# A change to a kernel

A Trainium2 kernel in Tile. Each change is traced through the code before it is run; then its result is given, and at the end why.

## The inputs

From the reference program:

~~~python
D_MODEL = 2048
BATCH = 1
SEQ = 1024
DEPTH = 1
D_MIX = D_MODEL
D_GMLP = D_MIX // 2
D_LRU = D_MIX - D_GMLP
CHUNK = 128
GMLP_HEAD_DIM = 128
N_GMLP_HEADS = D_GMLP // GMLP_HEAD_DIM
LRU_BLOCK = 128
N_LRU_BLOCKS = D_LRU // LRU_BLOCK
CONV_WIDTH = 4
LRU_C = 8.0
D_PLE = 256
EPS = 1e-6
D_IN_PROJ = 3 * D_GMLP + 2 * D_LRU
kernel_name = "hymba_gmlp_rglru_sandwich_ple"
_first_inputs = setup_inputs
_narrow_inputs = setup_inputs
~~~

The reference program's inputs, by name, type and shape:

~~~text
x: float32 [1, 1024, 2048]
p: float32 [1, 1, 1024, 256]
pre_g: float32 [1, 2048]
w_in: float32 [1, 2048, 5120]
gmlp_ln_g: float32 [1, 1024]
gmlp_ln_b: float32 [1, 1024]
gmlp_ws: float32 [1, 8, 128, 128]
gmlp_bs: float32 [1, 8, 128]
conv_w: float32 [1, 4, 1, 1024]
conv_b: float32 [1, 1024]
w_a: float32 [1, 8, 128, 128]
b_a: float32 [1, 8, 128]
w_x: float32 [1, 8, 128, 128]
b_x: float32 [1, 8, 128]
lam: float32 [1, 1024]
gmlp_out_g: float32 [1, 1024]
lru_out_g: float32 [1, 1024]
w_out: float32 [1, 2048, 2048]
post_g: float32 [1, 2048]
w_pe: float32 [1, 256, 2048]
w_pg: float32 [1, 2048, 2048]
~~~

## The kernel

This version passes the check below. Parts that the changes do not touch are left out, as marked.

~~~python
from contextlib import ExitStack
import concourse.bass as bass
import concourse.tile as tile
from concourse import mybir
from concourse.masks import make_identity
from concourse._compat import with_exitstack
F32 = mybir.dt.float32
F32R = mybir.dt.float32r
AF = mybir.ActivationFunctionType
ALU = mybir.AluOpType
P = 128
T = 1024
D = 2048
TH = 512
NH = 8
NC = 4
EPS = 1e-6
N_RAW = 5
N_HL = 3
N_ACT = 32
N_LD = 4
N_H = 8
_COLS = [("pre_g", 16), ("ln_g", 8), ("ln_b", 8), ("conv_w", 32), ("conv_b", 8), ("b_a", 8),
         ("b_x", 8), ("lam", 8), ("gmlp_out_g", 8), ("lru_out_g", 8), ("post_g", 16)]
_OFF = {}
_n = 0
for _name, _w in _COLS:
    _OFF[_name] = _n
    _n += _w
# ... lines 30 to 38 stand in the diff
def block_kernel(ctx: ExitStack, tc: tile.TileContext, xq, pT, w_v, w_l1, w_l2, w_u1, w_u2, w_o1, w_o2, w_g1,
                 w_g2, w_e, wsT, w_ax, cols, bs, outq):
    nc = tc.nc
    cpool = ctx.enter_context(tc.tile_pool(name="const", bufs=1))
    pool = ctx.enter_context(tc.tile_pool(name="work", bufs=1))
    zp = ctx.enter_context(tc.tile_pool(name="zp", bufs=8, space=bass.MemoryType.PSUM))
    dpool = ctx.enter_context(tc.tile_pool(name="spill", bufs=1, space=bass.MemoryType.DRAM))
    HALF = [slice(0, TH), slice(TH, T)]
    load, store = nc.sync, nc.scalar
    def dram(name, *shape):
        return dpool.tile(list(shape), F32, name=name)
    def quarters(name):
# ... lines 51 to 57 stand in the diff
    ones_r = cpool.tile([P, P], F32R, name="ones_r")
    ones = ones_r.bitcast(F32)
    ident = cpool.tile([P, P], F32, name="ident")
    def col(name, i):
        o = _OFF[name] + i
        return cv[:, o:o + 1]
    def t_raw():
        return pool.tile([P, T], F32, tag="raw", bufs=N_RAW, name="w_raw")
    def t_act(name, dtype=F32, shape=(P, 2, TH)):
        return pool.tile(list(shape), dtype, tag="act", bufs=N_ACT, name=name)
    def t_ld(name, shape=(P, 2, TH), dtype=F32):
        return pool.tile(list(shape), dtype, tag="ld", bufs=N_LD, name=name)
    def t_h(name):
        return pool.tile([P, TH], F32, tag="h", bufs=N_H, name=name)
    def psum(name="z"):
        return zp.tile([P, TH], F32, tag="z", name=name)
    def sub(out, a, b, engine=None):
        (engine or nc.vector).tensor_tensor(out=out, in0=a, in1=b, op=ALU.subtract)
    def add(out, a, b, engine=None):
        (engine or nc.vector).tensor_tensor(out=out, in0=a, in1=b, op=ALU.add)
    def mul(out, a, b, engine=None):
        (engine or nc.vector).tensor_tensor(out=out, in0=a, in1=b, op=ALU.mult)
    def copy(out, src):
        nc.scalar.activation(out=out, in_=src, func=AF.Copy)
    def split(hi, lo, src):
        copy(hi, src)
        sub(lo, src, hi.bitcast(F32))
# ... lines 85 to 94 left out
        ps = psum("g")
# ... lines 96 to 103 left out
    def spread(src, dst):
# ... lines 105 to 108 left out
        for r in (hi, lo):
            dgs.append(pool.tile([P, 4, P], F32R, tag="h", bufs=N_H, name="diag"))
# ... lines 111 to 113 left out
        ps = psum("g")
# ... lines 115 to 118 left out
    def add_sq(acc, src, first, tmp=None):
        if first:
            nc.scalar.activation(out=acc, in_=src, func=AF.Square)
        else:
            tmp = t_h("sq") if tmp is None else tmp
            nc.scalar.activation(out=tmp, in_=src, func=AF.Square)
            add(acc, acc, tmp, nc.gpsimd)
    smalls = {}
    def norm(accs, n, s, j, wait):
        yield wait
        small = cpool.tile([P, 4], F32, tag="small", bufs=4, name="small")
        smalls[j] = small
        rms_small(accs, n, small)
        yield 1
# ... lines 133 to 139 stand in the diff
            tc.add_manual_dep(ins.ins, marks[-1].ins.name,
                              mybir.DependencyInfo(mybir.DependencyClass.Sync, mybir.DependencyReason.DATA),
                              reason="load_late")
    def spawn(task):
        wait(task, [0, task])
    def wait(task, entry):
        n = next(task, None)
        if n is not None:
            entry[0] = n
            tasks.append(entry)
    def tick():
        for entry in tasks[:]:
            entry[0] -= 1
            if entry[0] <= 0 and entry in tasks:
                tasks.remove(entry)
                wait(entry[1], entry)
    def has(d, j):
        while j not in d:
            assert tasks, j
            print("forced", j, len(marks))
            tick()
        return d[j]
# ... lines 162 to 168 stand in the diff
        while n < len(steps):
            for m in range(0 if n == 0 else n + W_AHEAD, n + W_AHEAD + 1):
                if m < len(steps):
# ... lines 172 to 182 stand in the diff
            if steps[n].post is not None:
                steps[n].post()
            n += 1
        while tasks:
            tick()
    def weights(src, start=False):
        raw = t_raw()
        if start:
            for c in HALF:
                load.dma_start(out=raw[:, c], in_=src[:, c])
        else:
            load.dma_start(out=raw, in_=src)
        return raw
    def heads(raw, start=False):
        hl = pool.tile([P, 2, T], F32R, tag="hl", bufs=N_HL, name="w_hl")
        for c in HALF if start else (slice(0, T),):
# ... lines 199 to 208 stand in the diff
            self.made[v, c] = a
        def again(self, d, c):
            t = t_ld("t")
            load_late(t, d[c])
            return t
# ... lines 214 to 239 stand in the diff
                self.put("T4", c, x21)
        def calls(self, v, cs):
            return [lambda v=v, c=c: self.make(v, c) for c in cs]
# ... lines 243 to 249 stand in the diff
            m = 8 // self.n
            def mm(hl):
                pss = get()
                for i in range(m):
                    kp = j * m + i
                    a = [x[:, kp % 2] for x in self.acts.made[v, kp // 2]]
                    for n, (w, x) in enumerate(((0, 0), (1, 0), (0, 1))):
                        for u, ps in enumerate(pss):
                            o = (i * self.n + u) * P
                            ins = nc.tensor.matmul(ps, lhsT=hl[:, w, o:o + P], rhs=a[x],
# ... lines 260 to 263 left out
            return Step(prep, mm, (lambda: [f() for f in post]) if post else None,
                        self.acts.calls(v, range(j * m // 2, (j * m + m + 1) // 2)))
        def bank(self):
            pss = []
            def get():
                if not pss:
                    pss.extend(psum() for _ in range(self.n))
                return pss
# ... lines 272 to 355 stand in the diff
        def p2(self, u, ps):
            self.t[u] = t_h("c11")
            copy(self.t[u], ps)
        def p1(self, u, ps):
            t = self.t[u]
            add(t, t, ps)
            self.done(self.at + u, t)
        def put(self, k, u, ps):
            t = t_h(k)
            copy(t, ps)
            store.dma_start(out=self.d[self.at + u][k], in_=t)
        def u2(self, u, ps):
            self.put("u2", u, ps)
        def u4(self, u, ps):
            self.put("u4", u, ps)
    class Last2:
        def __init__(self, d, at, n, done):
            self.d, self.at, self.n, self.done, self.t = d, at, n, done, {}
        def load(self):
            for u in range(self.n):
                for k in ("u4", "u2"):
                    self.t[u, k] = t_h(k)
                    load_late(self.t[u, k], self.d[self.at + u][k])
        def p7(self, u, ps):
            t = t_h("c22")
            add(t, self.t[u, "u4"], ps)
            self.done(self.at + u, 3, t)
        def p74(self, u, ps):
            t = self.t[u, "u2"]
            add(t, t, ps)
            self.done(self.at + u, 2, t)
        def p3(self, u, ps):
# ... lines 388 to 394 stand in the diff
    store.dma_start(out=cv, in_=cols)
    make_identity(nc, ident)
    nc.vector.tensor_scalar(out=ones_r, in0=ident, scalar1=0.0, scalar2=1.0, op0=ALU.mult, op1=ALU.add)
    cs = cpool.tile([P, 8], F32, name="cs")
    ncs = cpool.tile([P, 8], F32, name="ncs")
    def softplus8():
# ... lines 401 to 447 left out
    def v_pass(j, n):
        pss = []
        def mm(i, c, hl, a):
            if not pss:
                pss.extend(psum() for _ in range(4))
            for e in range(2):
                for m, (x, w) in enumerate(((0, 0), (0, 1), (1, 0))):
                    for b, ps in enumerate(pss):
                        ins = nc.tensor.matmul(ps, lhsT=a[x][:, e, b * P:(b + 1) * P],
                                               rhs=hl[:, w, e * TH:(e + 1) * TH],
                                               start=(i, c, e, m) == (0, 0, 0, 0),
                                               stop=(i, c, e, m) == (1, NC - 1, 1, 2))
                        if (e, m, b) == (0, 0, 0):
                            marks.append(ins)
        def out(b):
            has(rb, j)
            t = t_h("v")
            nc.scalar.activation(out=t, in_=pss[b], func=AF.Gelu_apprx_tanh, scale=smalls[j][:, b:b + 1])
            nc.vector.bn_stats(out=st[:, 4 * j + b, n], in_=t)
            store.dma_start(out=v_d[4 * j + b][:, n], in_=t)
# ... lines 468 to 471 left out
        for i, c in order:
            first = (j, n, i, c) == (0, 0, 0, 0)
            a = []
            def acts(i=i, c=c, a=a):
# ... lines 476 to 481 left out
                elif j == 0:
                    load_x(2 * i + 1, c)
            def post(i=i, c=c):
                if (i, c) == order[-1]:
                    if n == 0:
                        spawn(norm([accx[j][:, 0], accx[j][:, 1]], D, rb, j, 1))
                    spawn(finish())
# ... lines 489 to 496 stand in the diff
        x = xr.pop((q, c))
        for e in range(2):
            nc.vector.scalar_tensor_tensor(out=t[:, e], in0=x[:, e],
                                           scalar=col("pre_g", 8 * (q // 2) + 2 * c + e),
# ... lines 501 to 517 stand in the diff
        ws = t_ld("ws", (P, NH, P))
        load_late(ws, wsT)
        for h in range(NH):
            nc.gpsimd.affine_select(out=ws[:, h], in_=ws[:, h], compare_op=ALU.is_ge, fill=0.0,
                                    base=0, pattern=[[1, P]], channel_multiplier=-1)
        mb = t_ld("mb", (P, NH, P))
        load_late(mb, bs.broadcast_to([P, NH * P]).rearrange("p (h t) -> p h t", h=NH))
# ... lines 525 to 546 left out
        for j in range(2):
            for h in range(NH):
# ... lines 549 to 553 left out
                m = t_h("m")
                nc.vector.scalar_tensor_tensor(
                    out=m.rearrange("p (c t) -> p c t", c=4), in0=ps.rearrange("p (c t) -> p c t", c=4),
                    scalar=col("ln_g", h), in1=mb[:, h].unsqueeze(1).broadcast_to([P, 4, P]),
                    op0=ALU.mult, op1=ALU.add)
# ... lines 559 to 567 stand in the diff
    class Lru:
        def __init__(self, b):
            self.b = b
        def load(self):
            b = self.b
            if b == 0:
                new_acc("b")
            self.xb, self.g = t_act("xb"), t_act("gb")
            load_late(self.xb[:, 0], l_d[b]["c11"])
            load_late(self.xb[:, 1], l_d[b]["u4"])
            load_late(self.g[:, 0], l_d[b]["u2"])
            wg = cpool.tile([P, 2 * P], F32, tag="wg", bufs=1, name="wg")
            load_late(wg, w_ax[b])
            self.wgs = cpool.tile([P, 2, 2 * P], F32R, tag="wgs", bufs=1, name="wgs")
            split(self.wgs[:, 0], self.wgs[:, 1], wg)
        def p7(self, u, ps):
            add(self.g[:, 1], self.xb[:, 1], ps)
        def p74(self, u, ps):
            add(self.g[:, 0], self.g[:, 0], ps)
        def p3(self, u, ps):
            add(self.xb[:, 1], self.xb[:, 1], ps)
            spawn(self.rest())
        def rest(self):
            b, g = self.b, self.g.rearrange("p a b -> p (a b)")
            xb = self.xb.rearrange("p a b -> p (a b)")
            xc = t_act("xc", shape=(P, T))
            cw = [col("conv_w", 4 * b + j) for j in range(4)]
            nc.vector.tensor_scalar(out=xc, in0=xb, scalar1=cw[3], scalar2=col("conv_b", b),
                                    op0=ALU.mult, op1=ALU.add)
            for j in (2, 1, 0):
                n = 3 - j
                nc.vector.scalar_tensor_tensor(out=xc[:, n:], in0=xb[:, :T - n], scalar=cw[j],
# ... lines 600 to 606 stand in the diff
                pss = [psum("g") for _ in HALF]
                for m, (w, x) in enumerate(((wh, xch), (wh, xcl), (wl, xch))):
                    for ps, s in zip(pss, HALF):
                        nc.tensor.matmul(ps, lhsT=w, rhs=x[:, s], start=m == 0, stop=m == 2)
                for ps, s in zip(pss, HALF):
                    nc.scalar.activation(out=dst[:, s], in_=ps, func=AF.Sigmoid, bias=col(bias, b))
            th, q = t_act("th", shape=(P, T)), t_act("q", shape=(P, T))
# ... lines 614 to 628 left out
            if b == NH - 1:
                for j, c in enumerate(HALF):
                    spawn(norm([acc["b"][:, c]], D // 2, s_b, j, 2))
    s_b, s_a, s_o = {}, {}, {}
    def put_u(h, k):
        def f(u, ps):
            t = t_h(k)
            copy(t, ps)
            store.dma_start(out=u_d[h][k], in_=t)
        return f
# ... lines 639 to 663 stand in the diff
            mul(g, g, u)
            mul(m, m, g)
# ... lines 666 to 700 stand in the diff
        normed.add((q, c))
        load_late(t, y_d[q][c])
        i, j = q // 2, q % 2
        s = has(s_b if i else s_a, j)
        for e in range(2):
            nc.vector.scalar_tensor_tensor(out=t[:, e], in0=t[:, e],
                                           scalar=col("lru_out_g" if i else "gmlp_out_g", 2 * c + e),
                                           in1=s, op0=ALU.mult, op1=ALU.mult)
# ... lines 709 to 740 stand in the diff
            t = t_ld("p")
# ... lines 742 to 816 stand in the diff
    import concourse.bacc as bacc
    from concourse.bass_utils import run_bass_kernel_spmd
    f = {k: np.asarray(v) for k, v in inputs.items()}
    def units(n1, n2, k1, k2, sizes):
        tiles = []
        at = 0
        for n in sizes:
# ... lines 824 to 836 left out
    u, v, ga, xb, gb = (w_in[:, 1024 * i:1024 * (i + 1)] for i in range(5))
# ... lines 838 to 841 left out
    o_n = (w_out[:, :1024], w_out[:, 1024:], 0, 1024)
    g_n = (w_pg[:, :1024], w_pg[:, 1024:], 0, 1024)
    cols = {
# ... lines 845 to 850 left out
        "b_x": f["b_x"][0].T,
        "lam": f["lam"][0].reshape(8, P).T,
        "gmlp_out_g": f["gmlp_out_g"][0].reshape(8, P).T,
        "lru_out_g": f["lru_out_g"][0].reshape(8, P).T,
        "post_g": f["post_g"][0].reshape(16, P).T,
    }
    arrays = {
# ... lines 858 to 872 stand in the diff
        "bs": f["gmlp_bs"][0].reshape(1, NH * P),
    }
    arrays = {k: np.ascontiguousarray(v) for k, v in arrays.items()}
    nc = bacc.Bacc("TRN2", target_bir_lowering=False, num_devices=1, dynamic_dma_scratch_size=1024)
    args = [nc.dram_tensor(k, v.shape, mybir.dt.from_np(v.dtype), kind="ExternalInput").ap()
            for k, v in arrays.items()]
    args.append(nc.dram_tensor("outq", (4, NH, P, TH), F32, kind="ExternalOutput").ap())
# ... lines 880 to 884 left out
~~~

## The check

Each version is built for the chip and then run in the instruction-level simulator with its race detector on. The run must end, and the outputs must be finite and agree with the reference within bounds. A version can fail by a data race, a semaphore race, a deadlock, NaN or inf, wrong values, a read of memory that it has not written, or a refusal by the build. The simulator fills memory that was never written with NaN and refuses most reads of bytes that still belong to an earlier tile. Tile gives a tile its slot at its first write; tiles of one tag take their slots in the order in which the code first writes them, while other ready work may be reordered; a deadlock over slots is found when the kernel is built. The race detector takes semaphore waits and drains, with what follows from them, as order. Queue order serves between TensorE's matmuls and transposes, except in the row-tile case below; on another engine it does not order a compute instruction's write after an earlier compute instruction's read, whatever the distance. It also counts as data races, when nothing orders them, two engines on one PSUM bank and 32-partition quadrant, reads included; two matmuls from different row tiles of one tiling mode into one bank and quadrant; and two Pool instructions in which different Q7 cores both read or both write the same 16 partitions, the cores being counted from each operand's start partition. A wait on an engine's compute instruction covers its earlier compute instructions. Most reads of SBUF or PSUM bytes last written under another tensor's name are refused, padding included.

## Change 1, to the kernel above

~~~diff
--- before.py
+++ after.py
@@ -30,9 +30,11 @@
 NCOL = _n
 TWOS = (2, 2, 2, 2)
 ONES = (1,) * 8
-SET2 = (2, 1, 1, 1, 1, 2)
-SET2_END = (2, 1, 1, 1, 1, 1, 1)
 PAIRS = ((2, 2), (2, 2))
+SETS = ((2, 2), (1,), (1,), (2,))
+SET1 = (2, 2, 1, 1, 2)
+B1 = (2, 2, 2, 1, 1)
+B2 = (2, 1, 1, 2, 2)
 W_AHEAD = 2
 A_AHEAD = 3
 @with_exitstack
@@ -51,7 +53,6 @@
         return [[dram(f"{name}{q}_{c}", P, 2, TH) for c in range(NC)] for q in range(4)]
     xn_d, y_d, yn_d, o_d, h_d = (quarters(n) for n in ("xn", "y", "yn", "o", "h"))
     m_d = [[dram(f"m{h}_{j}", P, TH) for j in range(2)] for h in range(NH)]
-    pe_d = [dram(f"pe{u}", P, 4, TH) for u in range(NH)]
     def parts(name, n, names):
         return [{k: dram(f"{name}{u}_{k}", P, TH) for k in names} for u in range(n)]
     cv = cpool.tile([P, NCOL], F32, name="cv")
@@ -133,7 +134,7 @@
         dst = pool.tile([P, TH], F32, tag="s", bufs=4, name="s")
         yield from spread(small, dst)
         s[j] = dst
-    marks, steps, tasks = [], [], []
+    marks, steps, tasks, early = [], [], [], {}
     def load_late(out, src):
         ins = load.dma_start(out=out, in_=src)
         if marks:
@@ -162,7 +163,7 @@
     class Step:
         def __init__(self, prep, mm, post=None, acts=()):
             self.prep, self.mm, self.post, self.acts = prep, mm, post, list(acts)
-            self.hl, self.now, self.lead = None, [], A_AHEAD
+            self.hl = None
             steps.append(self)
     def issue():
         n = 0
@@ -172,11 +173,10 @@
                     steps[m].hl = steps[m].prep()
             tick()
             for m in range(n, min(n + A_AHEAD + 1, len(steps))):
-                if m - n <= steps[m].lead:
-                    for f in steps[m].acts:
-                        f()
-                    steps[m].acts = ()
-            for f in steps[n].now:
+                for f in steps[m].acts:
+                    f()
+                steps[m].acts = ()
+            for f in early.get(n, ()):
                 f()
             steps[n].mm(steps[n].hl)
             steps[n].hl = None
@@ -199,10 +199,10 @@
             split(hl[:, 0, c], hl[:, 1, c], raw[:, c])
         return hl
     class Acts:
-        def __init__(self, name, fetch, t2_d=None, t1_d=None, made_t=False):
-            self.fetch, self.made, self.made_t = fetch, {}, made_t
-            self.t2_d = t2_d or [dram(f"{name}t2_{c}", P, 2, TH) for c in range(NC)]
-            self.t1_d = t1_d
+        def __init__(self, name, fetch, t_d=None, made_t=False, wide=None, apart=False):
+            self.fetch, self.made, self.made_t, self.apart = fetch, {}, made_t, apart
+            self.wide, self.keep_t1 = wide or t_ld, True
+            self.t1_d, self.t2_d = t_d or [[dram(f"{name}t{n}_{c}", P, 2, TH) for c in range(NC)] for n in (1, 2)]
         def put(self, v, c, src):
             a = t_act("a" + v + "h", F32R), t_act("a" + v + "l", F32R)
             split(a[0], a[1], src)
@@ -214,26 +214,27 @@
         def make(self, v, c):
             if (v, c) in self.made:
                 return
-            if v in ("11", "21"):
-                self.put(v, c, self.fetch({"11": 0, "21": 2}[v], c))
+            if v in ("11", "12", "21") or v == "22" and self.apart:
+                self.put(v, c, self.fetch({"11": 0, "12": 1, "21": 2, "22": 3}[v], c))
+            elif v in ("T1", "T2") and self.made_t:
+                self.put(v, c, self.again(self.t2_d if v == "T2" else self.t1_d, c))
             elif v in ("T1", "T2"):
-                if self.made_t:
-                    self.put(v, c, self.again(self.t2_d if v == "T2" else self.t1_d, c))
-                    return
-                x11, x12 = self.fetch(0, c), self.fetch(1, c)
+                x11, x12 = self.fetch(0, c), self.fetch(1, c, self.wide)
                 sub(x11, x12, x11)
-                x22 = self.fetch(3, c)
-                sub(x22, x22, x11)
-                store.dma_start(out=self.t2_d[c], in_=x22)
-                self.put("T2", c, x22)
-                if self.t1_d is not None:
+                x22 = self.fetch(3, c, self.wide)
+                t2 = t_ld("t2")
+                sub(t2, x22, x11)
+                store.dma_start(out=self.t2_d[c], in_=t2)
+                self.put("T2", c, t2)
+                if self.keep_t1:
                     store.dma_start(out=self.t1_d[c], in_=x11)
                 self.put("T1", c, x11)
             elif v in ("T3", "22"):
                 x12, x22 = self.fetch(1, c), self.fetch(3, c)
                 sub(x12, x22, x12)
                 self.put("T3", c, x12)
-                self.put("22", c, x22)
+                if not self.apart:
+                    self.put("22", c, x22)
             else:
                 x21, t2 = self.fetch(2, c), self.again(self.t2_d, c)
                 sub(x21, x21, t2)
@@ -243,7 +244,7 @@
     class Group:
         def __init__(self, w, n, acts):
             self.w, self.n, self.acts = w, n, acts
-            self.raws = {}
+            self.raws, self.keep, self.s_d = {}, False, None
         def raw(self, q, j):
             return weights(self.w[j, q])
         def step(self, get, v, j, prep, fresh=True, post=None):
@@ -272,84 +273,134 @@
             return get
         def each(self, f, get, last):
             return [lambda u=u: f(u, get()[u]) for u in range(self.n)] if last else []
-        def set1a(self, p1, p2):
+        def set1a(self, p2):
             tiles, end = range(self.n), self.n - 1
             pb = self.bank()
-            self.pa = self.bank()
             for j in tiles:
                 self.step(pb, "21", j, lambda j=j: heads(self.raw(1, j)), True, self.each(p2, pb, j == end))
+        def set1b(self, p1):
+            tiles, end = range(self.n), self.n - 1
+            self.pa = self.bank()
+            def prep(j):
+                raw = self.raw(0, j)
+                if self.keep:
+                    self.raws[0, j] = raw
+                return heads(raw)
             for j in tiles:
-                self.step(self.pa, "11", j, lambda j=j: heads(self.raw(0, j)), True,
+                self.step(self.pa, "11", j, lambda j=j: prep(j), True,
                           self.each(p1, self.pa, j == end))
-        def set1b(self, u2, u4):
-            tiles, end, s1 = range(self.n), self.n - 1, {}
-            def prep_t2(j):
-                a21, a22, a11 = self.raw(2, j), self.raw(3, j), self.raw(0, j)
+        def set1c(self, u2):
+            tiles, end = range(self.n), self.n - 1
+            def prep(j):
+                a11 = self.raws.pop((0, j)) if self.keep else self.raw(0, j)
+                a21, a22 = self.raw(2, j), self.raw(3, j)
                 add(a21, a21, a22)
                 sub(a22, a21, a11)
-                s1[j] = a21
+                if self.s_d is None:
+                    self.raws["s1", j] = a21
+                else:
+                    store.dma_start(out=self.s_d[j], in_=a21)
                 return heads(a22)
             for j in tiles:
-                self.step(self.pa, "T2", j, lambda j=j: prep_t2(j), False, self.each(u2, self.pa, j == end))
+                self.step(self.pa, "T2", j, lambda j=j: prep(j), False, self.each(u2, self.pa, j == end))
+        def set1d(self, u4):
+            tiles, end = range(self.n), self.n - 1
+            def prep(j):
+                return heads(self.raws.pop(("s1", j)) if self.s_d is None else weights(self.s_d[j]))
             for j in tiles:
-                self.step(self.pa, "T1", j, lambda j=j: heads(s1.pop(j)), False,
-                          self.each(u4, self.pa, j == end))
-        def set2(self, p7, p74, p3, late=False):
-            tiles, r = range(self.n), self.raws
-            end = self.n - 1
-            pa, pb = self.bank(), self.bank()
+                self.step(self.pa, "T1", j, lambda j=j: prep(j), False, self.each(u4, self.pa, j == end))
+        def plain(self, v1, v2, second, done):
+            tiles, end = range(self.n), self.n - 1
+            banks = self.bank(), self.bank()
             first = len(steps)
-            def prep_t3(j):
+            for m, (v, k) in enumerate(((v1, second), (v2, 1 - second))):
+                for i in range(2):
+                    for j in tiles:
+                        self.step(banks[i], v, j, lambda q=2 * i + k, j=j: heads(self.raw(q, j)), m == 0,
+                                  self.each(lambda u, ps, i=i: done(i, u, ps), banks[i], m and j == end))
+            return steps[first:]
+        def set2(self, p7, p74, p3, late=True):
+            first = len(steps)
+            self.set2_7(p7)
+            if not late:
+                self.set2_4(p74, False)
+            self.set2_3(p3, late)
+            if late:
+                self.set2_4(p74, True)
+            return steps[first:]
+        def set2_7(self, p7):
+            tiles, end = range(self.n), self.n - 1
+            self.pa = self.bank()
+            def prep(j):
                 a11, a21 = self.raw(0, j), self.raw(2, j)
                 sub(a11, a11, a21)
-                r["s3", j] = a11
+                self.raws["s3", j] = a11
                 return heads(a11)
-            def prep_22(j):
-                a12 = self.raw(1, j)
+            for j in tiles:
+                self.step(self.pa, "T3", j, lambda j=j: prep(j), True, self.each(p7, self.pa, j == end))
+        def s4(self, j, a22):
+            a12 = self.raw(1, j)
+            sub(a12, a12, a22, nc.gpsimd)
+            add(a12, a12, self.raws.pop(("s3", j)))
+            return a12
+        def set2_4(self, p74, late):
+            tiles, end = range(self.n), self.n - 1
+            def prep(j):
                 if late:
-                    r["22", j] = self.raw(3, j)
-                a22 = r["22", j] if late else r.pop(("22", j))
-                sub(a12, a12, a22, nc.gpsimd)
-                add(a12, a12, r.pop(("s3", j)))
-                return heads(a12)
-            def prep_t4(j):
+                    return heads(self.raws.pop(("22", j)))
+                a22 = self.raw(3, j)
+                if self.s_d is None:
+                    self.raws["22", j] = a22
+                else:
+                    store.dma_start(out=self.s_d[j], in_=self.s4(j, a22))
+                return heads(a22)
+            for j in tiles:
+                self.step(self.pa, "T4", j, lambda j=j: prep(j), False, self.each(p74, self.pa, j == end))
+        def set2_3(self, p3, late):
+            tiles, end = range(self.n), self.n - 1
+            pb = self.bank()
+            def prep(j):
                 if late:
-                    return heads(r.pop(("22", j)))
-                r["22", j] = self.raw(3, j)
-                return heads(r["22", j])
-            def t4():
-                for j in tiles:
-                    self.step(pa, "T4", j, lambda j=j: prep_t4(j), False, self.each(p74, pa, j == end))
+                    self.raws["22", j] = self.raw(3, j)
+                    return heads(self.s4(j, self.raws["22", j]))
+                if self.s_d is None:
+                    return heads(self.s4(j, self.raws.pop(("22", j))))
+                return heads(weights(self.s_d[j]))
             for j in tiles:
-                self.step(pa, "T3", j, lambda j=j: prep_t3(j), True, self.each(p7, pa, j == end))
-            if not late:
-                t4()
-            for j in tiles:
-                self.step(pb, "22", j, lambda j=j: prep_22(j), True, self.each(p3, pb, j == end))
-            if late:
-                t4()
-            return steps[first:]
+                self.step(pb, "22", j, lambda j=j: prep(j), True, self.each(p3, pb, j == end))
     def groups(w, sizes, acts):
         at = 0
         for n in sizes:
             yield at, Group(w[at:at + n], n, acts)
             at += n
-    def set1(w, sets, acts, make):
-        at = 0
+    sums = [0]
+    def sum_places(n):
+        sums[0] += 1
+        return [dram(f"s{sums[0]}_{j}", P, T) for j in range(n)]
+    def set1(w, at, sets, acts, make, early_half=False):
         for sizes in sets:
-            first, both = len(steps), []
+            both = []
             for n in sizes:
                 both.append((Group(w[at:at + n], n, acts), make(at, n)))
+                both[-1][0].keep = sizes == (1,)
                 at += n
             for g, f in both:
-                g.set1a(f.p1, f.p2)
+                g.set1a(f.p2)
             for g, f in both:
-                g.set1b(f.u2, f.u4)
-        return steps[first:]
-    def ahead(some, calls):
-        n = -(-len(calls) // len(some))
-        for i, s in enumerate(some):
-            s.now.extend(calls[i * n:(i + 1) * n])
+                g.set1b(f.p1)
+            if early_half and sizes is sets[-1]:
+                for g, f in both:
+                    g.s_d = sum_places(g.n)
+                    g.set1c(f.u2)
+                for g, f in both:
+                    g.set1d(f.u4)
+            else:
+                for g, f in both:
+                    g.set1c(f.u2)
+                    g.set1d(f.u4)
+    def ahead(at, calls):
+        for i, f in enumerate(calls):
+            early.setdefault(at[i * len(at) // len(calls)], []).append(f)
     class First1:
         def __init__(self, d, at, done):
             self.d, self.at, self.done, self.t = d, at, done, {}
@@ -388,7 +439,7 @@
             t = self.t[u, "u4"]
             add(t, t, ps)
             self.done(self.at + u, 1, t)
-        def run(self, group, late=False):
+        def run(self, group, late=True):
             some = group.set2(self.p7, self.p74, self.p3, late)
             some[0].acts.append(self.load)
             return some
@@ -489,8 +540,8 @@
             Step(lambda i=i, c=c, first=first: heads(weights(w_v[c, 2 * n + i], first), first),
                  lambda hl, i=i, c=c, a=a: mm(i, c, hl, a), post, [acts])
         return steps[-len(order):]
-    def fetch_x(q, c):
-        t = t_ld("xn")
+    def fetch_x(q, c, new=t_ld):
+        t = new("xn")
         if (q, c) not in xr:
             load_late(t, xn_d[q][c])
             return t
@@ -501,17 +552,18 @@
                                            in1=has(rb, q % 2), op0=ALU.mult, op1=ALU.mult)
         store.dma_start(out=xn_d[q][c], in_=t)
         return t
-    xt1_d = [dram(f"xt1_{c}", P, 2, TH) for c in range(NC)]
-    ax1 = Acts("x", fetch_x, t1_d=xt1_d)
+    ax1 = Acts("x", fetch_x)
     v_pass(0, 0)
     v_pass(0, 1)
     v_pass(1, 0)
-    some = v_pass(1, 1)
-    some[0].acts.append(softplus8)
-    ahead(some, ax1.calls("11", range(NC)) + ax1.calls("21", range(NC)))
+    first = len(steps)
+    v_pass(1, 1)
+    steps[first].acts.append(softplus8)
+    ahead(range(first, first + 8), ax1.calls("21", range(NC)) + ax1.calls("11", range(NC)))
+    first = len(steps)
     l_d = parts("l", NH, ("c11", "u2", "u4"))
     u_d = parts("u", NH, ("p7", "p74", "p3"))
-    some = set1(w_l1, PAIRS, ax1, lambda at, n: First1(
+    set1(w_l1, 0, SETS, ax1, lambda at, n: First1(
         l_d, at, lambda u, t: store.dma_start(out=l_d[u]["c11"], in_=t)))
     def mixing():
         yield 1
@@ -559,9 +611,11 @@
                 store.dma_start(out=m_d[h][j], in_=m)
                 if h % 2:
                     yield 1
-    ax2 = Acts("x", fetch_x, t2_d=ax1.t2_d)
-    some[7].now.append(lambda: spawn(mixing()))
-    ahead(some[8:], [f for c in range(NC) for f in ax2.calls("T3", [c]) + ax2.calls("22", [c])])
+    ax2 = Acts("x", fetch_x, (ax1.t1_d, ax1.t2_d))
+    ahead(range(first, first + 8, 2), ax1.calls("T2", range(NC)))
+    first = len(steps) - 8
+    ahead([first], [lambda: spawn(mixing())])
+    ahead(range(first + 2, first + 8), ax2.calls("T3", range(NC)))
     acc = {}
     def new_acc(name):
         acc[name] = pool.tile([P, T], F32, tag="acc", bufs=1, name=name)
@@ -600,7 +654,7 @@
                                                in1=xc[:, n:], op0=ALU.mult, op1=ALU.add)
             xch, xcl = t_act("xch", F32R, (P, T)), t_act("xcl", F32R, (P, T))
             split(xch, xcl, xc)
-            yield 3
+            yield 4
             r, i = t_act("r", shape=(P, T)), t_act("i", shape=(P, T))
             for n, (dst, bias) in enumerate(((r, "b_a"), (i, "b_x"))):
                 wh, wl = self.wgs[:, 0, n * P:(n + 1) * P], self.wgs[:, 1, n * P:(n + 1) * P]
@@ -639,25 +693,32 @@
     for at in range(NH + 1):
         if at < NH:
             l = Lru(at)
-            some = Group(w_l2[at:at + 1], 1, ax2).set2(l.p7, l.p74, l.p3, late=at == 0)
+            some = Group(w_l2[at:at + 1], 1, ax2).set2(l.p7, l.p74, l.p3)
             some[0].acts.append(l.load)
         if at > 0:
             some = Group(w_u2[at - 1:at], 1, ax2).set2(*(put_u(at - 1, k) for k in ("p7", "p74", "p3")))
-    ax3 = Acts("x", fetch_x, t2_d=ax1.t2_d, t1_d=xt1_d, made_t=True)
-    ahead(some[1:], ax3.calls("11", range(NC)))
+    ax3 = Acts("x", fetch_x, (ax1.t1_d, ax1.t2_d), made_t=True)
+    ahead(range(len(steps) - 2, len(steps)), ax3.calls("21", range(NC)))
     class LastU:
         def __init__(self, at, n):
             self.at, self.n, self.t = at, n, {}
         def load(self, j):
             for n in range(self.n):
                 h = self.at + n
-                for k in ("p3", "p7") if j else ("p74",):
-                    self.t[n, k] = t_h(k)
-                    load_late(self.t[n, k], u_d[h][k])
-                self.t[n, j] = t_h("m")
-                load_late(self.t[n, j], m_d[h][j])
-        def gated(self, n, j, u, g):
-            h, m = self.at + n, self.t.pop((n, j))
+                if j:
+                    t = t_act("p37")
+                    self.t[n, 1, "u"], self.t[n, 1, "g"] = t[:, 0], t[:, 1]
+                    load_late(t[:, 0], u_d[h]["p3"])
+                    load_late(t[:, 1], u_d[h]["p7"])
+                    self.t[n, 1, "m"] = t_h("m")
+                else:
+                    t = t_act("p74m")
+                    self.t[n, 0, "g"], self.t[n, 0, "m"] = t[:, 0], t[:, 1]
+                    load_late(t[:, 0], u_d[h]["p74"])
+                load_late(self.t[n, j, "m"], m_d[h][j])
+        def gated(self, n, j):
+            h = self.at + n
+            m, u, g = (self.t.pop((n, j, k)) for k in ("m", "u", "g"))
             nc.scalar.activation(out=u, in_=u, func=AF.Gelu_apprx_tanh)
             mul(m, m, u)
             nc.scalar.activation(out=u, in_=g, func=AF.Sigmoid)
@@ -666,35 +727,43 @@
             store.dma_start(out=y_d[j][h // 2][:, h % 2], in_=m)
             if (h, j) == (0, 0):
                 new_acc("a")
-            add_sq(acc["a"][:, HALF[j]], m, h == 0, u)
+            if self.at < NH - 4:
+                add_sq(acc["a"][:, HALF[j]], m, h == 0, u)
+                return
+            nc.scalar.activation(out=u, in_=m, func=AF.Square)
+            if h < NH - 2:
+                add(acc["a"][:, HALF[j]], acc["a"][:, HALF[j]], u)
+                return
+            squares_a[j].append(u)
             if h == NH - 1:
-                spawn(norm([acc["a"][:, HALF[j]]], D // 2, s_a, j, 1))
+                spawn(norm([acc["a"][:, HALF[j]], *squares_a[j]], D // 2, s_a, j, 1))
         def p2(self, n, ps):
-            self.t[n] = t_h("u0")
-            copy(self.t[n], ps)
+            self.t[n, 0, "u"] = t_h("u0")
+            copy(self.t[n, 0, "u"], ps)
         def p1(self, n, ps):
-            add(self.t[n], self.t[n], ps)
+            add(self.t[n, 0, "u"], self.t[n, 0, "u"], ps)
         def u2(self, n, ps):
-            g = self.t.pop((n, "p74"))
+            g = self.t[n, 0, "g"]
             add(g, g, ps)
-            self.gated(n, 0, self.t.pop(n), g)
+            self.gated(n, 0)
         def u4(self, n, ps):
-            u1, g1 = self.t.pop((n, "p3")), self.t.pop((n, "p7"))
-            add(g1, g1, ps)
-            add(u1, u1, ps)
-            self.gated(n, 1, u1, g1)
+            u, g = self.t[n, 1, "u"], self.t[n, 1, "g"]
+            add(g, g, ps)
+            add(u, u, ps)
+            self.gated(n, 1)
+    squares_a = {0: [], 1: []}
     lasts = []
     def last_u(at, n):
         lasts.append(LastU(at, n))
         return lasts[-1]
     first = len(steps)
-    some = set1(w_u1, ((2, 2), (2,), (2,)), ax3, last_u)
-    for l, n in zip(lasts, (8, 12, 20, 28)):
-        for j in range(2):
-            steps[first + n + 2 * j].acts.append(lambda l=l, j=j: l.load(j))
+    set1(w_u1, 0, PAIRS, ax3, last_u, True)
+    for l, ns in zip(lasts, ((8, 10), (12, 14), (24, 28), (26, 30))):
+        for j, n in enumerate(ns):
+            steps[first + n].acts.append(lambda l=l, j=j: l.load(j))
     normed = set()
-    def fetch_y(q, c):
-        t = t_ld("y")
+    def fetch_y(q, c, new=t_ld):
+        t = new("y")
         if (q, c) in normed:
             load_late(t, yn_d[q][c])
             return t
@@ -709,32 +778,83 @@
         store.dma_start(out=yn_d[q][c], in_=t)
         return t
     o_u = parts("ou", NH, ("u2", "u4"))
-    started = set()
-    def done_o(u, q, t, last=None):
+    started, squares = set(), {0: [], 1: []}
+    def done_o(u, q, t):
         store.dma_start(out=o_d[q][u // 2][:, u % 2], in_=t)
         j = q % 2
-        if last is not None:
+        if u >= NH - 2 and q > 0:
             sq = t_h("sq")
             nc.scalar.activation(out=sq, in_=t, func=AF.Square)
-            last.setdefault(j, []).append(sq)
-            if len(last[j]) == (2, 4)[j]:
-                spawn(norm([acc["o"][:, HALF[j]], *last[j]], D, s_o, j, 1))
+            squares[j].append(sq)
+            if len(squares[j]) == 2:
+                spawn(norm([acc["o"][:, HALF[j]], *squares[j]], D, s_o, j, 1))
             return
-        if j not in started and not started:
+        if not started:
             new_acc("o")
         add_sq(acc["o"][:, HALF[j]], t, j not in started)
         started.add(j)
-    ay1 = Acts("y", fetch_y)
-    ahead(some[2:6], ay1.calls("21", range(NC)))
+    def plain_o(j):
+        def done(i, u, ps):
+            t = t_h("o")
+            copy(t, ps)
+            done_o(u, 2 * i + j, t)
+        return done
+    ay1 = Acts("y", fetch_y, wide=t_act)
     first = len(steps)
-    some = set1(w_o1, PAIRS, ay1, lambda at, n: First1(o_u, at, lambda u, t: done_o(u, 0, t)))
-    steps[first + 2].lead = 2
-    ay2 = Acts("y", fetch_y, t2_d=ay1.t2_d)
-    ahead(some[8:], [f for c in range(NC) for f in ay2.calls("T3", [c]) + ay2.calls("22", [c])])
-    last_sq = {}
-    for at, g in groups(w_o2, SET2, ay2):
-        last = last_sq if at + g.n == NH else None
-        some = Last2(o_u, at, g.n, lambda u, q, t, last=last: done_o(u, q, t, last)).run(g, at == 0)
+    ahead(range(first - 4, first), ay1.calls("21", range(NC)))
+    Group(w_o1[0:2], 2, ay1).plain("21", "11", 1, plain_o(0))
+    ahead(range(first + 4, first + 12, 2), ay1.calls("T2", range(NC)))
+    set1(w_o1, 2, SETS[:-1], ay1, lambda at, n: First1(o_u, at, lambda u, t: done_o(u, 0, t)))
+    ay2 = Acts("y", fetch_y, (ay1.t1_d, ay1.t2_d), apart=True)
+    first = len(steps)
+    ahead(range(first - 3, first - 1), ay2.calls("22", range(NC)))
+    ahead(range(first - 1, first + 1), ay2.calls("12", range(NC)))
+    Group(w_o1[0:2], 2, ay2).plain("22", "12", 1, plain_o(1))
+    ahead(range(first + 1, first + 8), ay2.calls("T3", range(NC)) + ay2.calls("T4", range(NC)))
+    for at in (2, 3):
+        Last2(o_u, at, 1, done_o).run(Group(w_o2[at:at + 1], 1, ay2))
+    both = [(Group(w_o2[at:at + 2], 2, ay2), Last2(o_u, at, 2, done_o)) for at in (4, 6)]
+    for g, f in both:
+        n = len(steps)
+        g.s_d = sum_places(2)
+        g.set2_7(f.p7)
+        g.set2_4(f.p74, False)
+        steps[n].acts.append(f.load)
+    for g, f in both:
+        g.set2_3(f.p3, False)
+    normed_h = set()
+    def fetch_h(q, c, new=t_ld):
+        t = new("h")
+        if (q, c) in normed_h:
+            load_late(t, h_d[q][c])
+            return t
+        normed_h.add((q, c))
+        i, j = q // 2, q % 2
+        load_late(t, o_d[q][c])
+        x = t_act("x2")
+        load_late(x, xq[q, c])
+        for e in range(2):
+            nc.vector.scalar_tensor_tensor(out=t[:, e], in0=t[:, e],
+                                           scalar=col("post_g", 8 * i + 2 * c + e),
+                                           in1=has(s_o, j), op0=ALU.mult, op1=ALU.mult)
+        add(t, t, x)
+        store.dma_start(out=h_d[q][c], in_=t)
+        return t
+    z_u = parts("zu", NH, ("c11", "c21", "u2", "u4"))
+    def put_z(u, k, t):
+        store.dma_start(out=z_u[u][k], in_=t)
+    def plain_z(i, u, ps):
+        t = t_h("z")
+        copy(t, ps)
+        put_z(u, ("c11", "c21")[i], t)
+    ah1 = Acts("h", fetch_h, wide=t_act)
+    ah1.keep_t1 = False
+    first = len(steps)
+    ahead(range(first - 2, first + 4), ah1.calls("21", range(NC)) + ah1.calls("11", range(NC)))
+    Group(w_g1[0:2], 2, ah1).plain("21", "11", 1, plain_z)
+    ahead(range(first + 4, first + 14, 2), ah1.calls("T2", range(NC)))
+    set1(w_g1, 2, SETS[:-1], ah1, lambda at, n: First1(z_u, at, lambda u, t: put_z(u, "c11", t)))
+    ah2 = Acts("h", fetch_h, (ah1.t1_d, ah1.t2_d), apart=True)
     pa = []
     def make_p():
         for k in range(2):
@@ -742,75 +862,73 @@
             load_late(t, pT[k].rearrange("p (j t) -> p j t", j=2))
             pa.append((t_act("pah", F32R), t_act("pal", F32R)))
             split(pa[k][0], pa[k][1], t)
-    some[0].acts.append(make_p)
+    class OutZ(Last2):
+        def __init__(self, at, n):
+            Last2.__init__(self, z_u, at, n, lambda u, q, t: self.out(u - at, q, t))
+            self.h, self.hl, self.e = {}, {}, {}
+        def load_e(self):
+            if not pa:
+                make_p()
+            for u in range(self.n):
+                raw = t_raw()
+                load_late(raw[:, 0:TH], w_e[self.at + u])
+                self.hl[u] = t_act("we", F32R)
+                split(self.hl[u][:, 0], self.hl[u][:, 1], raw[:, 0:TH])
+        def load_h(self, *ks):
+            for u in range(self.n):
+                at = self.at + u
+                for i in range(2):
+                    t = t_ld("hz")
+                    for j in range(2):
+                        load_late(t[:, j], h_d[2 * i + j][at // 2][:, at % 2])
+                        self.h[u, 2 * i + j] = t[:, j]
+                for k in ks:
+                    self.t[u, k] = t_h(k)
+                    load_late(self.t[u, k], z_u[at][k])
+        def product_e(self, q):
+            i, j = q // 2, q % 2
+            for u in range(self.n):
+                ps = self.e[u, q] = psum("e")
+                for k in range(2):
+                    o = (2 * i + k) * P
+                    for n, (w, x) in enumerate(((0, 0), (1, 0), (0, 1))):
+                        nc.tensor.matmul(ps, lhsT=self.hl[u][:, w, o:o + P], rhs=pa[k][x][:, j],
+                                         start=k == 0 and n == 0, stop=k == 1 and n == 2)
+        def out(self, u, q, t, z=None):
+            nc.scalar.activation(out=t, in_=t if z is None else z, func=AF.Sigmoid)
+            mul(t, t, self.e.pop((u, q)))
+            add(t, t, self.h.pop((u, q)))
+            store.dma_start(out=outq[q, self.at + u], in_=t)
+        def old(self, q, k):
+            self.product_e(q)
+            for u in range(self.n):
+                self.out(u, q, self.t.pop((u, k)))
+        def beside(self, step, f):
+            mm = step.mm
+            step.mm = lambda hl: (f(), mm(hl))
+        def run(self, group):
+            some, n = group.set2(self.p7, self.p74, self.p3), self.n
+            some[0].acts.extend((self.load, self.load_e))
+            some[n - 1].acts.append(lambda: self.load_h("c11"))
+            for i, q in enumerate((3, 1, 2)):
+                self.beside(some[(i + 1) * n - 1], lambda q=q: self.product_e(q))
+            self.beside(some[n], lambda: self.old(0, "c11"))
+        def plain(self, i, u, ps):
+            self.out(u, 2 * i + 1, t_h("z"), ps)
     first = len(steps)
-    def mm_e(n, hl):
-        for b in (2 * n, 2 * n + 1):
-            pss = [psum(), psum()]
-            for k in range(2):
-                o = ((b % 4) * 2 + k) * P
-                for i, (w, x) in enumerate(((0, 0), (1, 0), (0, 1))):
-                    for j, ps in enumerate(pss):
-                        ins = nc.tensor.matmul(ps, lhsT=hl[:, w, o:o + P], rhs=pa[k][x][:, j],
-                                               start=k == 0 and i == 0, stop=k == 1 and i == 2)
-                        if (b, k, i, j) == (2 * n, 0, 0, 0):
-                            marks.append(ins)
-            for j, ps in enumerate(pss):
-                t = t_h("pe")
-                copy(t, ps)
-                store.dma_start(out=pe_d[b % 8][:, 2 * (b // 8) + j], in_=t)
-    we = {}
-    def prep_e(n):
-        if n % 2 == 0:
-            we[0] = heads(weights(w_e[n // 2]))
-        return we[0]
-    for n in range(8):
-        Step(lambda n=n: prep_e(n), lambda hl, n=n: mm_e(n, hl))
-    some = steps[first:]
-    normed_h = set()
-    def fetch_h(q, c):
-        t = t_ld("h")
-        if (q, c) in normed_h:
-            load_late(t, h_d[q][c])
-            return t
-        normed_h.add((q, c))
-        i, j = q // 2, q % 2
-        load_late(t, o_d[q][c])
-        for e in range(2):
-            x = t_h("x2")
-            load_late(x, xq[q, c][:, e])
-            nc.vector.scalar_tensor_tensor(out=t[:, e], in0=t[:, e],
-                                           scalar=col("post_g", 8 * i + 2 * c + e),
-                                           in1=has(s_o, j), op0=ALU.mult, op1=ALU.mult)
-            add(t[:, e], t[:, e], x)
-        store.dma_start(out=h_d[q][c], in_=t)
-        return t
-    z_u = parts("zu", NH, ("u2", "u4"))
-    phs = {}
-    def load_ph(u, q):
-        ph = phs[u, q] = t_ld("ph")
-        load_late(ph[:, 0], pe_d[u][:, q])
-        load_late(ph[:, 1], h_d[q][u // 2][:, u % 2])
-    def done_z(u, q, t):
-        ph = phs.pop((u, q))
-        nc.scalar.activation(out=t, in_=t, func=AF.Sigmoid)
-        mul(t, t, ph[:, 0])
-        add(t, t, ph[:, 1])
-        store.dma_start(out=outq[q, u], in_=t)
-    def ph_calls(at, n, q):
-        return [lambda u=u: load_ph(u, q) for u in range(at, at + n)]
-    ah1 = Acts("h", fetch_h)
-    ahead(some[4:], ah1.calls("21", range(NC)) + ah1.calls("11", range(NC)))
-    first = len(steps)
-    some = set1(w_g1, PAIRS, ah1, lambda at, n: First1(z_u, at, lambda u, t: done_z(u, 0, t)))
-    for at, n in ((0, 3), (2, 7), (4, 19), (6, 23)):
-        steps[first + n].acts.extend(ph_calls(at, 2, 0))
-    ah2 = Acts("h", fetch_h, t2_d=ah1.t2_d)
-    ahead(some[8:], [f for c in range(NC) for f in ah2.calls("T3", [c]) + ah2.calls("22", [c])])
-    for at, g in groups(w_g2, SET2_END, ah2):
-        some = Last2(z_u, at, g.n, done_z).run(g, at == 0)
-        for i, q in enumerate((3, 1, 2) if at == 0 else (3, 2, 1)):
-            some[(i + 1) * g.n - 1].acts.extend(ph_calls(at, g.n, q))
+    ahead(range(first - 3, first - 1), ah2.calls("12", range(NC)))
+    ahead(range(first - 1, first + 1), ah2.calls("22", range(NC)))
+    z = OutZ(0, 2)
+    some = Group(w_g1[0:2], 2, ah2).plain("12", "22", 0, z.plain)
+    some[2].acts.append(z.load_e)
+    some[3].acts.append(lambda: z.load_h("c11", "c21"))
+    z.beside(some[4], lambda: z.old(0, "c11"))
+    z.beside(some[5], lambda: z.product_e(1))
+    z.beside(some[6], lambda: z.old(2, "c21"))
+    z.beside(some[7], lambda: z.product_e(3))
+    ahead(range(first + 2, first + 9), ah2.calls("T3", range(NC)) + ah2.calls("T4", range(NC)))
+    for at in range(2, NH):
+        OutZ(at, 1).run(Group(w_g2[at:at + 1], 1, ah2))
     issue()
 def kernel(**inputs):
     import numpy as np
@@ -858,15 +976,15 @@
         "xq": f["x"][0].T.reshape(2, 4, 2, P, 2, TH).transpose(0, 4, 1, 3, 2, 5).reshape(4, 4, P, 2, TH),
         "pT": f["p"][0, 0].T.reshape(2, P, T),
         "w_v": np.stack(wv),
-        "w_l1": units(xb, gb, 0, 1024, TWOS),
+        "w_l1": units(xb, gb, 0, 1024, SET1),
         "w_l2": units(xb, gb, 0, 1024, ONES),
         "w_u1": units(u, ga, 0, 1024, TWOS),
         "w_u2": units(u, ga, 0, 1024, ONES),
-        "w_o1": units(*o_n, TWOS),
-        "w_o2": units(*o_n, SET2),
-        "w_g1": units(*g_n, TWOS),
-        "w_g2": units(*g_n, SET2_END),
-        "w_e": f["w_pe"][0].reshape(2, P, 4, 4, P).transpose(2, 1, 3, 0, 4).reshape(4, P, T),
+        "w_o1": units(*o_n, B1),
+        "w_o2": units(*o_n, B2),
+        "w_g1": units(*g_n, B1),
+        "w_g2": units(*g_n, ONES),
+        "w_e": f["w_pe"][0].reshape(2, P, 2, NH, P).transpose(3, 1, 2, 0, 4).reshape(NH, P, TH),
         "wsT": f["gmlp_ws"][0].transpose(2, 0, 1),
         "w_ax": np.concatenate([f["w_a"][0], f["w_x"][0]], axis=2),
         "cols": np.concatenate([cols[n] for n, _ in _COLS], axis=1),
~~~

### Trace

1. The diff, in order.
 - Constants: SET2 and SET2_END go; SETS, SET1, B1 and B2 come. N_RAW 5, N_HL 3, N_LD 4, N_H 8 and A_AHEAD 3 do not change.
 - `pe_d` is dropped. `early` replaces `now`, and `lead` is dropped.
 - Acts: `wide`, `apart`, `keep_t1`, a separate `t2` tile of tag ld, new cases "12" and "22".
 - Group: set1a to set1d, `plain`, set2_7, set2_4, set2_3, and an optional DRAM place `s_d`.
 - set1 and ahead take positions. The Lru yield goes from 3 to 4.
 - LastU moves gate inputs to tag act; squares_a is added.
 - Output projection: tiles 0-1 plain, 2-7 fast, the last four as `both`; done_o uses `squares`.
 - Gate: OutZ computes the embedding product beside the steps. Weight layouts follow.

2. Do the layouts match the groups? SETS consumes 0-3, 4, 5, 6-7 and SET1 is (2,2,1,1,2). The o1 and g1 groups are 0-1, then 2-3, 4-5, 6, 7, against B1 = (2,2,2,1,1). The o2 groups are 2, 3, 4-5, 6-7, against B2 = (2,1,1,2,2). g2 runs singles 2 to 7 over ONES. All agree.

3. Are the products in `plain` paired correctly? With second=1, the first round pairs "21" with q=2*i+1 (1, then 3), and the second pairs "11" with q=0, then 2. That is A12·X21 + A11·X11 and A22·X21 + A21·X11. With ("12","22",0) the pairing is q=0,2 with X12, then q=1,3 with X22. `done` gets i, so plain_o(j) stores quarter 2*i+j. Correct. The two banks pairs hold four PSUM tiles of eight.

4. Does `make` for T1/T2 exceed four ld slots? x11, x12, x22 and t2 make four for ax1, where `wide` is t_ld; with ay1 and ah1, x12 and x22 are in tag act. Four tiles fit N_LD = 4, and `sub(t2, x22, x11)` needs nothing beyond them. It does not block on its own.

5. LastU and tag h. With n=2, j=0 takes two "u0" tiles; its gate and m sit in act tile "p74m". j=1 takes two "m" tiles. Two pairs give at most eight in all, and the load positions (24, 28) and (26, 30) stagger them. No certain cycle is visible.

6. Tag h in the `both` loop. `Last2.load` writes, per u, `for k in ("u4", "u2"): self.t[u, k] = t_h(k)`. With n=2 that is four tiles for at=4 and four for at=6. Let N be the first step of at=4. `set2_7` adds steps N and N+1, `set2_4` adds N+2 and N+3, so `n` for at=6 is N+4, and `steps[n].acts.append(f.load)` puts its load there.

7. When are those loads written? In issue, `for m in range(n, min(n + A_AHEAD + 1, len(steps)))` covers n to n+3, now without the `lead` test. At n = N+1 it covers N+4. So the load of at=6 is called in iteration N+1, before `steps[n].mm` and before `steps[n].post()`. The load of at=4 came at iteration N-3. By then the code has written eight long-lived h tiles: u4 and u2 for u = 4, 5, 6, 7.

8. What comes next in tag h? The post of N+1 is p7, because `j == end` is j=1. It does `t = t_h("c22")` and `add(t, self.t[u, "u4"], ps)`. This is a ninth tile with N_H = 8. First writes follow code order, so c22 waits for one of the eight to be released.

9. Can any be released first?
 - at=4 u2 ends at p74, which follows the T4 matmuls of N+2 and N+3. Those accumulate into the same `self.pa` bank that p7 must read first, so they wait for p7.
 - at=4 u4 is used again in p3 (`t = self.t[u, "u4"]`), and the p3 of both pairs comes after both set2_4 groups. Its own matmuls use another bank, but their steps need hl tiles written after those of T4.
 - at=6 u2 ends at its p74, behind its own p7. That p7 needs its own c22, written later in tag h than the waiting c22.
 - at=6 u4 ends at its p3, later still.

10. Could reordering of TensorE work open the p3 route? Tag hl has 3 slots, written in code order: T4 of at=4 (two), T3 of at=6 (two), T4 of at=6 (two), then set2_3. The T4 hl tiles of at=4 cannot be released before their matmuls, which wait for p7. They keep two of three slots. With one slot, at=6's T3 tiles can pass, but its T4 matmuls need its p7 read, which needs a c22 behind the stuck one. The first at=6 T4 tile then holds the last slot, and no set2_3 weight gets one. The cycle is closed: c22 waits for a slot, the slot for p74 or p3, those for matmuls, and those for the add into c22.

11. Did the unchanged code avoid this? SET2 was (2,1,1,1,1,2): a pair held four tiles beside a single's two, six in all, leaving slots for c22 and sq. The new pair beside a pair removes that margin.

12. The norm of the output projection. For u >= 6 and q > 0, j=1 receives q=3 from p7 and q=1 from p3: four squares. The code now spawns at `len(squares[j]) == 2`, where it was `(2, 4)[j]`. The two q=3 squares of u = 6, 7 trigger norm at step N+5, before set2_3 adds q=1 for u = 4 to 7. s_o[1] would lack four of sixteen tiles, making the scale about 15% too large. This is a second fault, of wrong values, met only if the kernel runs.

13. OutZ: for n=1, load takes two h tiles, load_h one more, c22 another. Four of eight, so this part has room. product_e writes its PSUM tile before `old` or p7 reads it.

14. Ranking: the tag h cycle follows from fixed counts and code order, on every schedule, and is found while the slots are assigned at build. The short norm could show only in a run that should never start. The forecast is that the build reports a deadlock.

Verdict before the run: it deadlocks (chance of passing: 2 in 100).

### Result

The version deadlocked.

~~~text
DeadlockException: Deadlock detected!
Tile c22_8661 (needed by I-8662, InstTensorTensor from kernel.py::78) is waiting for a slot of tag 'h' of pool 'work' (bufs=8); all of that tag's slots are held by u2_8471, u2_8475, u2_8631, u2_8635, u4_8469, u4_8473, u4_8629, u4_8633.
Tile w_hl_8790 (needed by I-8791, InstActivation from kernel.py::82) is waiting for a slot of tag 'hl' of pool 'work' (bufs=3); all of that tag's slots are held by w_hl_8590, w_hl_8626, w_hl_8754.
Tile w_raw_9059 (needed by I-9060, InstDMACopy from kernel.py::194) is waiting for a slot of tag 'raw' of pool 'work' (bufs=5); all of that tag's slots are held by w_raw_8783, w_raw_8827, w_raw_8879, w_raw_8925, w_raw_8983.
If the tiles on a line above must be live at the same time, raise bufs= for their tag or give some of them another tag.
  line 998, in kernel: with tile.TileContext(nc) as tc:
~~~

## Trying a fix

Steps 6 to 10 found it: c22_8661 waits while four u4 and four u2 hold tag h's eight slots; the hl and raw lines follow. The second pair's load must follow the first pair's p74. Step 12's short norm and OutZ's four early "hz" tiles are mended too.

~~~diff
--- before.py
+++ after.py
@@ -783,5 +783,5 @@
         store.dma_start(out=o_d[q][u // 2][:, u % 2], in_=t)
         j = q % 2
-        if u >= NH - 2 and q > 0:
+        if u >= NH - 2 and q in (1, 2):
             sq = t_h("sq")
             nc.scalar.activation(out=sq, in_=t, func=AF.Square)
@@ -820,5 +820,5 @@
         g.set2_7(f.p7)
         g.set2_4(f.p74, False)
-        steps[n].acts.append(f.load)
+        steps[n + 3].acts.append(f.load)
     for g, f in both:
         g.set2_3(f.p3, False)
@@ -922,5 +922,5 @@
     some = Group(w_g1[0:2], 2, ah2).plain("12", "22", 0, z.plain)
     some[2].acts.append(z.load_e)
-    some[3].acts.append(lambda: z.load_h("c11", "c21"))
+    some[4].acts.append(lambda: z.load_h("c11", "c21"))
     z.beside(some[4], lambda: z.old(0, "c11"))
     z.beside(some[5], lambda: z.product_e(1))
~~~

The second load now comes in iteration N+4: six h tiles stay, leaving two for c22 and sq. Quarter 3 goes straight into acc, so two squares complete each norm and none is held across p7. The "hz" tiles now follow the last "22" fetch, which otherwise would wait for an ld slot behind results that need it. The left-out rms_small may need h slots, and the gate phase has not been scheduled yet. Chance of passing: 77 in 100.

The patched version passed the check.

The run confirms that the build completes and the outputs agree; it tested no hunk alone and was not made on a chip. "must follow the first pair's p74" is too strong: another tag for u4 and u2, as `t_act("p37")` in `LastU`, would break the same cycle, if that tag has slots for them. The patch cures the fault; it calls the loads of both pairs three iterations later, though still before the p7 that first reads them. The remark on `rms_small` guesses at left-out lines.

## Why change 1 failed

Slots of one tag go out in code order of first write, and a slot returns only after its tile's last use; that rule is Tile's. Before the change each `set2` group finished its three products before the next began. The norm has its own rule: it must start only when every square of its half is in `acc` or in its list.

On a chip. The build stops while the instructions are being ordered, so no program exists and nothing reaches a chip.

The trace in hindsight. Steps 6 to 10 decided it, and the message confirms them.

Step 13 is false in "Four of eight". Each single has three steps, so the next group's u4, u2 and c11 are written before the current p7. Three plus three plus one c22 makes seven, which still fits.

Its "so this part has room" also leaves out `OutZ(0, 2)` and tag `ld`. By the code, `load_h` on `some[3]` fills all four `ld` slots with "hz" before the early "22" calls for c = 2 and 3 need one, and the first "hz" tile is freed only after a product that uses them. The failing build did not report that second cycle; the patched version removes it by moving the call to `some[4]`.

Step 12's second fault recounts correctly: four of sixteen squares missing, root of 16/12, about 15 percent. It was not run. The patched version does not have it, since quarter 3 now goes into `acc` and the two listed squares of each half are its last.

To carry over. When groups that used to finish one by one are interleaved in phases, count per pool tag all tiles still held when a short-lived tile is first written, including loads called `A_AHEAD` steps early and tiles that end in a middle phase, as u2 does. Check that the short-lived tile has a slot, or that one of the held tiles can be freed without it.
